# A change to a kernel

A Trainium2 kernel in raw Bass. Each change is traced through the code before it is run; then its result is given, and at the end why.

## The inputs

From the reference program:

~~~python
D_MODEL = 2048
BATCH = 1
SEQ = 512
DEPTH = 1
CHUNK = 64
Q_BLOCK = 128
D_MIX = D_MODEL
FOX_WIDTH = D_MIX // 2
GLA_WIDTH = D_MIX - FOX_WIDTH
FOX_HEAD_DIM = 128
FOX_HEADS = FOX_WIDTH // FOX_HEAD_DIM
GLA_HEADS = 4
GLA_DV = GLA_WIDTH // GLA_HEADS
GLA_DK = GLA_DV // 2
GLA_KEY_WIDTH = GLA_HEADS * GLA_DK
GLA_GATE_RANK = 16
GLA_GATE_TEMP = 16.0
D_FF = 4 * D_MODEL
N_MOD = 6
EPS = 1e-6
IN_SIZES = (FOX_WIDTH, FOX_WIDTH, FOX_WIDTH, FOX_HEADS,
            GLA_KEY_WIDTH, GLA_KEY_WIDTH, GLA_WIDTH, GLA_GATE_RANK, GLA_WIDTH)
IN_OFFSETS = tuple(int(o) for o in np.cumsum(IN_SIZES)[:-1])
D_IN_PROJ = int(sum(IN_SIZES))
kernel_name = "hymba_fox_gla_sandwich_adaln_block"
_drawn_inputs = setup_inputs
def setup_inputs(seed: int = 0) -> dict:
    key = jax.random.key(seed)
    ks = jax.random.split(key, 20)
    nrm = lambda k, shape, s: jax.random.normal(k, shape, jnp.float32) * s
    gain = lambda k, shape: 1.0 + nrm(k, shape, 0.02)
    L = DEPTH
    return {
        "x": nrm(ks[0], (BATCH, SEQ, D_MODEL), 1.0),
        "c": nrm(ks[1], (BATCH, D_MODEL), 1.0),
        "w_ada": nrm(ks[2], (L, D_MODEL, N_MOD * D_MODEL), 0.5 * D_MODEL ** -0.5),
        "b_ada": nrm(ks[3], (L, N_MOD * D_MODEL), 0.02),
        "g_pre_mix": gain(ks[4], (L, D_MODEL)),
        "g_post_mix": gain(ks[5], (L, D_MODEL)),
        "w_in": nrm(ks[6], (L, D_MODEL, D_IN_PROJ), D_MODEL ** -0.5),
        "b_fgate": 2.0 + nrm(ks[7], (L, FOX_HEADS), 0.1),
        "w_gla_a2": nrm(ks[8], (L, GLA_GATE_RANK, GLA_KEY_WIDTH), GLA_GATE_RANK ** -0.5),
        "b_gla_a2": nrm(ks[9], (L, GLA_KEY_WIDTH), 0.02),
        "g_fox_out": gain(ks[10], (L, FOX_HEADS, FOX_HEAD_DIM)),
        "g_gla_out": gain(ks[11], (L, GLA_HEADS, GLA_DV)),
        "w_out": nrm(ks[12], (L, D_MIX, D_MODEL), D_MIX ** -0.5),
        "g_pre_mlp": gain(ks[13], (L, D_MODEL)),
        "g_post_mlp": gain(ks[14], (L, D_MODEL)),
        "w_mlp_in": nrm(ks[15], (L, D_MODEL, D_FF), D_MODEL ** -0.5),
        "w_mlp_out": nrm(ks[16], (L, D_FF, D_MODEL), D_FF ** -0.5),
    }
def setup_inputs(seed=0):
    import zlib
    import numpy as np
    out = dict(_drawn_inputs(seed))
    spreads = {}
    factors = {'g_pre_mix': 6.624,
     'g_post_mix': 21.421,
     'b_fgate': 6.149,
     'b_gla_a2': 8.0,
     'g_fox_out': 200.0,
     'g_gla_out': 70.855,
     'g_pre_mlp': 84.828,
     'g_post_mlp': 106.097}
    for name, (base, spread) in spreads.items():
        noise = np.random.default_rng([zlib.crc32(name.encode()), seed]).standard_normal(out[name].shape)
        drawn = base * np.exp(spread * noise) if base else spread * noise
        out[name] = __import__('jax').numpy.asarray(drawn.astype(out[name].dtype))
    for name, factor in factors.items():
        out[name] = (out[name] * factor).astype(out[name].dtype)
    return out
~~~

## The kernel

This version passes the check below. Parts that the changes do not touch are left out, as marked.

~~~python
from contextlib import ExitStack
import numpy as np
import concourse.bass as bass
from concourse import mybir
F32 = mybir.dt.float32
F32R = mybir.dt.float32r
ALU = mybir.AluOpType
ACT = mybir.ActivationFunctionType
AX_X = mybir.AxisListType.X
P = 128
KIB = 1024
def build_block(nc, x, c, w_ada, b_ada, g_pre_mix, g_post_mix, w_in, b_fgate, w_gla_a2, b_gla_a2,
                g_fox_out, g_gla_out, w_out, g_pre_mlp, g_post_mlp, w_mlp_in, w_mlp_out, out):
    _, SEQ, D = x.shape
    KT = D // P
    TB = SEQ // P
    FOX_HEADS, FOX_DIM = g_fox_out.shape[1:]
    GLA_HEADS, GLA_DV = g_gla_out.shape[1:]
# ... lines 19 to 41 left out
    MM_G = KT // 2
# ... lines 43 to 47 left out
    M_OUT = GROUPS * MM_G
# ... lines 49 to 51 left out
    RAW_OUT = 16 * GROUP_DMAS * (GROUPS * MM_G // 2)
# ... lines 53 to 55 left out
    S_BLOCKS = KT // 4
    M_BLOCKS = 2 * S_BLOCKS
# ... lines 58 to 71 left out
    with ExitStack() as ctx:
        base = 16512
        R_A = base
        R_B = R_A + 64 * KIB
        R_C = R_B + 32 * KIB
        R_G = R_C + 48 * KIB
        R_T = R_G + 12 * KIB
        R_AD = R_G + 32 * KIB
        R_GG = R_AD + 16 * KIB
        R_K = R_GG + 8 * KIB
        def at(name, shape, offset, dt=F32):
            return nc.alloc_sbuf_tensor_at(name, shape, dt, offset=offset)
        in_hi = at("in_hi", [P, KT, SEQ], R_A, F32R)
        in_lo = at("in_lo", [P, KT, SEQ], R_A + 32 * KIB, F32R)
        in_tmp = at("in_tmp", [P, KT, SEQ], R_A + 32 * KIB)
        x_raw = at("x_raw", [P, TB, D], R_A + 32 * KIB)
        x_junk = at("x_junk", [P, D], R_A)
# ... lines 89 to 94 left out
        v_sum = at("v_sum", [P, 2, 1024], R_A)
        o_junk = at("o_junk", [P, 4, 512], R_A + 8 * KIB)
        y_t1 = at("y_t1", [P, 2, 4, 512], R_A + 16 * KIB)
        y_t2 = at("y_t2", [P, 2, 4, 512], R_A + 32 * KIB)
        RAW2_AT = (R_C + 32 * KIB, R_C + 40 * KIB, R_AD, R_AD + 8 * KIB, R_A + 56 * KIB)
        v_raw = [at(f"v_raw{s}", [P, 2, 1024], RAW2_AT[s]) for s in range(5)]
        v_op = [at(f"v_op{s}", [P, 2, 1024], R_C + 8 * KIB * s, F32R) for s in range(4)]
        w_raw = [at(f"w_raw{s}", [P, 2048], R_C + 8 * KIB * s) for s in range(2)]
        w_hi = [at(f"w_hi{s}", [P, 2048], R_C + 8 * KIB * (2 + s), F32R) for s in range(2)]
        w_lo = [at(f"w_lo{s}", [P, 2048], R_C + 8 * KIB * (4 + s), F32R) for s in range(2)]
# ... lines 105 to 114 stand in the diff
        rows_c = at("rows_c", [KT, P], R_B)
        rows_b = at("rows_b", [20, P], R_G + 16 * KIB + 512)
        wm_raw = at("wm_raw", [P, KT, 40], R_T + 8 * KIB)
        g_prod = at("g_prod", [P, KT, 40], R_G + 17 * KIB)
        g_sum = at("g_sum", [P, 40], R_T + 11 * KIB)
        g_col = at("g_col", [40, 1], R_T + 11 * KIB + 512)
        f_z = at("f_z", [40, SEQ], R_T + 4 * KIB)
        f_a = at("f_a", [40, SEQ], R_T + 6 * KIB)
        cumb = [at(f"cumb{n}", [P, SEQ], R_T + 2 * KIB * n) for n in range(2)]
        bias = at("bias", [P, SEQ], R_T + 4 * KIB)
        logit = at("logit", [P, SEQ], R_T + 6 * KIB)
        prob = at("prob", [P, SEQ], R_T + 8 * KIB)
        prob_t = at("prob_t", [P, SEQ], R_T + 10 * KIB)
        fv_tok = at("fv_tok", [P, 2, TB, P], R_T + 12 * KIB)
        f_o = at("f_o", [P, P], R_T + 16 * KIB)
        f_junk = at("f_junk", [P, P], R_T + 16 * KIB + 512)
        neg_max, row_max, row_sum, row_inv, f_ms, f_r = [
            at(name, [P, 8], R_T + 17 * KIB + 32 * n) for n, name in enumerate(
                ("neg_max", "row_max", "row_sum", "row_inv", "f_ms", "f_r"))]
        causal = at("causal", [P, P], R_T + 17 * KIB + 256)
        states = at("states", [P, NCH, GLA_DV], R_T)
        g_z = at("g_z", [P, SEQ], R_T)
        g_e = at("g_e", [P, SEQ], R_T + 2 * KIB)
        g_cum = at("g_cum", [P, NCH, CHUNK], R_T + 4 * KIB)
        g_dif = at("g_dif", [P, NCH, CHUNK], R_T + 6 * KIB)
        sig = grp[:, GV0:GV1 + 1, :]
        g_junk = at("g_junk", [P, GLA_DV], R_T + 4 * KIB)
        gv_tok = at("gv_tok", [P, TB, GLA_DV], R_T + 8 * KIB)
        kd_tok = at("kd_tok", [P, TB, P], R_T + 12 * KIB)
        g_o = at("g_o", [P, TB, GLA_DV], R_T + 14 * KIB)
        chunk_on = at("chunk_on", [P, SEQ], R_T + 18 * KIB)
# ... lines 146 to 151 left out
        gg = at("gg", [P, D], R_GG)
# ... lines 153 to 184 left out
        pair = [ctx.enter_context(nc.psum_tensor(f"pair{b}", [P, 2, 512], F32)) for b in range(4)]
        bank = [pair[b // 2][:, b % 2, :] for b in range(8)]
        BA, BB = bank[6], bank[7]
# ... lines 188 to 191 left out
        def sem(name):
            return ctx.enter_context(nc.semaphore(name))
# ... lines 194 to 204 left out
        xres_in = [sem(f"xres_in{t}") for t in range(TB)]
        x1_out = sem("x1_out")
        x1_in = [sem(f"x1_in{t}") for t in range(TB)]
        out_done = sem("out_done")
# ... lines 209 to 214 stand in the diff
        hi_done = sem("hi_done")
        lo_done = sem("lo_done")
        w_used = sem("w_used")
        tile_sum = sem("tile_sum")
# ... lines 219 to 318 left out
        def arrived_group(r, mm):
            return 16 * GROUP_DMAS * (r * (MM_G // 2) + mm // 2 + 1)
# ... lines 321 to 355 left out
        def raw_arrived(u, role):
            s = raw_at[u][role]
            return v_in[s], 32 * (raw_uses[s].index((u, role)) + 1)
# ... lines 359 to 362 left out
        def hid_arrived(o):
            q = hid_at[o]
            return hop_in[q], 32 * (hid_uses[q].index(o) + 1)
# ... lines 366 to 376 left out
        def out_psum(cg):
            return pair[(X, W)[cg // 2]][:, cg % 2, :]
        def quarters(dc):
            return y_t1[:, :, dc, :], y_t1[:, :, 2 + dc, :], y_t2[:, :, dc, :], y_t2[:, :, 2 + dc, :]
# ... lines 381 to 388 stand in the diff
            return r * (GLA_TILES - 1) + (FOX_GROUPS + b + 1)
        def group_view(t):
            return t[:, 0:2 * TILES * P].rearrange("p (k n) -> p k n", k=2)
        def gla_view(t):
            return group_view(t)[:, :, 0:GLA_TILES * P]
# ... lines 394 to 397 left out
        block = ctx.enter_context(nc.Block())
        @block.sync
        def _(sp):
# ... lines 401 to 403 left out
            def load_fox(r, mm, wait=True):
                if wait:
                    slot_free(r * MM_G + mm)
                dst = group_view(w_raw[mm % 2])
                for k in range(2):
                    src = w_in_t[:, 2 * mm + k, 0:3 * FOX_WIDTH].rearrange("p (s n) -> p s n", s=3)
                    to = dst[:, k, :].rearrange("p (s n) -> p s n", s=3)
                    for part in (slice(0, 2), slice(2, 3)):
                        sp.dma_start(to[:, part, :], src[:, part, bass.ds(r * 2 * P, 2 * P)])\
                            .then_inc(w_in_s[mm % 2], 16)
            def load_gla(h, mm):
                slot_free((FOX_GROUPS + h) * MM_G + mm)
                dst = group_view(w_raw[mm % 2])
# ... lines 417 to 423 left out
            def load_fill(u):
                for j in range(2):
                    sp.dma_start(fill_w[u][:, j, :, :], second_gates(2 * u + j)).then_inc(fill_in[u // 2], 16)
# ... lines 427 to 446 left out
            def load_m2(u, role):
# ... lines 448 to 450 left out
                for h, block in enumerate(blocks_of(unit_at[u][0])):
                    sp.dma_start(dst[:, h, :].rearrange("p (m n) -> p m n", m=2),
                                 w_m2_t[:, block, f_half, :, col:col + 512])\
                        .then_inc(v_in[raw_at[u][role]], 16)
            def load_hidden(o):
                q = hid_at[o]
                for h, block in enumerate(blocks_of(PAIR_OF[o // 7])):
                    src = hid_dram[block].rearrange("p (l s) n -> p l s n", l=2)[:, :, HID_SLOT[o % 7], :]
                    sp.dma_start(hid_part(hid_r[h], q).bitcast(F32), src).then_inc(hop_in[q], 16)
            def load_x1(role):
                t = ROLE_OF_T.index(role)
# ... lines 462 to 467 left out
            def load_f(f, i):
                sp.wait_ge(am_used, f * F_ITEMS + (F_USED + i - 1))
                for part, col in enumerate((SCALE_F, SHIFT_F)):
                    sp.dma_start(af_item[i % 2][:, :, part, :],
                                 w_ada_t[:, 2 * i:2 * i + 2, bass.ds(f * 512 + col, 512)]).then_inc(am_in[i % 2], 16)
            def load_g(h, i):
                sp.wait_ge(am_used, h * G_ITEMS + (G_USED + i - 1))
                for part in range(2):
                    k = 4 * i + 2 * part
                    sp.dma_start(ag_item[i % 2][:, 2 * part:2 * part + 2, :],
# ... lines 478 to 489 left out
            def load_am(n):
                if n >= 4:
                    sp.wait_ge(am_used, n - 3)
                block, i = divmod(n, 4)
                col = (SCALE_M, SHIFT_M)[block // S_BLOCKS] + block % S_BLOCKS * 512
# ... lines 495 to 500 left out
            def load_wm(u):
# ... lines 502 to 504 left out
                sp.dma_start(wm_raw[:, k, 0:RANK], w_in_t[:, k, GA_COL:GA_COL + RANK]).then_inc(fill_in[u // 2], 16)
                sp.dma_start(wm_raw[:, k, 32:32 + FOX_HEADS], w_in_t[:, k, FF_COL:FF_COL + FOX_HEADS])\
                    .then_inc(fill_in[u // 2], 16)
            sp.dma_start(rows_c[:, :], c[0:1, :].rearrange("o (k p) -> (o k) p", p=P)).then_inc(c_in, 16)
            for t in range(TB):
                load_x(t)
            for block in range(S_BLOCKS):
                for n in range(4 * block, 4 * block + 4):
                    load_am(n)
                for u in (2 * block, 2 * block + 1):
# ... lines 515 to 521 stand in the diff
                    load_fox(0, mm, wait=mm > 1)
            def load_cumb(f):
                sp.wait_ge(ev_act, 3 * f + 1)
                for n in range(2):
                    sp.dma_start(cumb[n][:, :], cum_dram[bass.ds(2 * f + n, 1), :].to_broadcast([P, SEQ]))\
# ... lines 527 to 529 left out
            with sp.Fori(1, FOX_GROUPS) as r:
                for mm in range(MM_G):
# ... lines 532 to 539 left out
            for mm in range(MM_G):
# ... lines 541 to 547 left out
            with sp.Fori(0, GLA_HEADS - 1) as h:
                for mm in range(MM_G):
# ... lines 550 to 646 left out
        def _(pe):
            def split_mm(dst, a, b, start, stop, onto=False):
                pe.matmul(dst, a[0], b[0], start=start, stop=False, skip_group_check=onto)
                pe.matmul(dst, a[0], b[1], start=False, stop=False, skip_group_check=onto)
                return pe.matmul(dst, a[1], b[0], start=False, stop=stop, skip_group_check=onto)
# ... lines 652 to 713 left out
            def fox_slot(s, f):
# ... lines 715 to 728 left out
                if s % 3 == 1 and 7 <= s <= 28:
# ... lines 730 to 734 left out
                    for t in range(i + 1):
                        last = pe.matmul(BB[:, 0:P], prob_t[:, t * P:t * P + P], fv_tok[:, j // TB, t, :],
# ... lines 737 to 741 left out
            def fox_out_transpose(f, j):
                pe.wait_ge(fox_norm, 8 * f + j + 1)
                return pe.transpose(BB[:, P:2 * P], f_o[:, :], ident[:, :])
            def gla_slot(s, h, last_head=False):
# ... lines 746 to 753 left out
                if s in (1, 3):
                    if s == 3:
                        pe.wait_ge(gla_v_tok, 2 * h + 1)
                    for t in range(TB):
                        last = pe.transpose(BB[:, t * P:t * P + P], grp[:, GV0 + s // 2, t * P:t * P + P], ident[:, :])
# ... lines 759 to 764 left out
                if s in (10, 13):
# ... lines 766 to 769 left out
                    for n in range(4):
                        t, rows = (n + 4 * (s == 13)) // 2, slice(CHUNK * (n % 2), CHUNK * (n % 2) + CHUNK)
                        last = pe.matmul((BA, BB)[n % 2][:, (n // 2) * GLA_DV:(n // 2 + 1) * GLA_DV],
                                         kd_tok[rows, t, :], gv_tok[rows, t, :], start=True, stop=True)
                    last.then_inc(gla_u, 1)
                if s in (16, 17):
                    if s == 16:
                        pe.wait_ge(gla_state, 2 * h + 2)
                    for n in range(4):
                        ch = n + 4 * (s == 17)
                        rows = slice(CHUNK * (n % 2), CHUNK * (n % 2) + CHUNK)
                        last = pe.matmul((BA, BB)[s - 16][rows, (n // 2) * GLA_DV:(n // 2 + 1) * GLA_DV],
# ... lines 782 to 784 left out
                if s in (23, 24):
# ... lines 786 to 788 left out
                    for t in range(TB):
                        last = pe.transpose((BA, BB)[half][:, t * P:t * P + P],
# ... lines 791 to 797 left out
            pe.transpose(BB[:, 0:KT], rows_c[:, :], ident[0:KT, 0:KT]).then_inc(c_steps, 1)
            pe.wait_ge(rows_in, 16 * 9)
            pe.transpose(bank[5][:, 0:6 * KT], rows_a[:, :], ident[0:6 * KT, 0:6 * KT])
            pe.transpose(bank[5][:, 128:148], rows_b[:, :], ident[0:20, 0:20]).then_inc(rows_steps, 1)
            for k in range(KT):
# ... lines 803 to 807 left out
                for t in range(TB):
                    last = pe.transpose(bank[k % TILES][:, t * P:t * P + P], x_raw[:, t, k * P:k * P + P], ident[:, :])
                last.then_inc(x_tr, 1)
            def sum_columns(block):
                pe.wait_ge(am_used, 4 * block + 4)
                if block:
                    pe.wait_ge(am_col, block)
                for j in range(4):
                    col = block // S_BLOCKS * 4 + j
                    last = pe.matmul(BA[:, col:col + 1], am_acc[block % 4][:, j * P:j * P + P], ones[:, 0:1],
                                     start=True, stop=True)
                last.then_inc(am_sum, 1)
# ... lines 820 to 839 stand in the diff
                    sum_columns(FOX_SUMS[s])
                if s == 30:
                    pe.wait_ge(g_ready, 1)
                    pe.matmul(BA[0:40, 8:9], g_sum[:, :], ones[:, 0:1], start=True, stop=True).then_inc(misc_sum, 1)
            group_steps(0, True, start_slot, TILES)
# ... lines 845 to 868 left out
            def x1_transpose(n):
# ... lines 870 to 878 left out
                for t in range(cols.start // P, cols.stop // P):
                    last = pe.transpose(bank[4 + n % 4][:, t * P:t * P + P], y[:, t, k * P:k * P + P], ident[:, :])
# ... lines 881 to 883 left out
            def out_steps(cg):
# ... lines 885 to 889 left out
                for k, t in steps:
# ... lines 891 to 912 left out
                    last = split_mm(bank[4 * (cg % 2) + t][:, :], (in_hi[:, k, cols], in_lo[:, k, cols]), (hi, lo),
# ... lines 914 to 918 left out
                    if cg == 1 and k == KT - 2 and t == 0:
                        pe.wait_ge(y_mul, TB)
                        g_rows(GLA_HEADS - 1, bank[3])
# ... lines 922 to 1024 left out
        def _(act):
            def split_hi(m, arrived, n, view=whole_view):
                act.wait_ge(w_in_s[n], arrived)
                act.wait_ge(w_used, m - 1)
                act.activation(view(w_hi[n]), view(w_raw[n]), ACT.Copy).then_inc(hi_done, 1)
# ... lines 1030 to 1037 left out
            def evict_gla(r):
                for b in range(0, GLA_TILES, 2):
                    if b < GLA_TILES - 1:
                        act.wait_ge(tile_sum, gla_tile_count(r, b))
                    else:
                        act.wait_ge(w_used, r * MM_G + MM_G)
                    act.activation(grp[:, b, :], bank[b][:, :], ACT.Copy).then_inc(ev_act, 1)
# ... lines 1045 to 1060 left out
            def fox_slot(s, f):
# ... lines 1062 to 1081 left out
                if s % 3 == 0 and 6 <= s <= 27:
# ... lines 1083 to 1087 left out
                    act.activation(prob_t[:, 0:n], BB[:, 0:n], ACT.Copy).then_inc(fox_p_tok, 1)
# ... lines 1089 to 1094 left out
            def gla_slot(s, h):
# ... lines 1096 to 1098 left out
                if s in (2, 4):
                    half = s // 2 - 1
                    act.wait_ge(gla_v_tr, 2 * h + s // 2)
                    act.activation(gv_tok[:, :, half * P:half * P + P],
                                   BB[:, :].rearrange("p (t d) -> p t d", t=TB), ACT.Copy).then_inc(gla_v_tok, 1)
# ... lines 1104 to 1112 left out
                if s == 9:
                    act.wait_ge(gla_k_tr, h + 1)
                    act.activation(kd_tok[:, :, :], BA[:, :].rearrange("p (t d) -> p t d", t=TB), ACT.Copy)\
                        .then_inc(gla_k_tok, 1)
                if s in (17, 18):
                    n = s - 17
                    act.wait_ge(gla_o, 2 * h + n + 1)
                    act.activation(g_o[:, 2 * n:2 * n + 2, :],
                                   (BA, BB)[n][:, :].rearrange("p (t d) -> p t d", t=2), ACT.Copy,
# ... lines 1122 to 1132 left out
            act.activation(c_act[:, :], BB[:, 0:KT], ACT.Exp, scale=-1.0).then_inc(c_steps, 1)
            act.wait_ge(c_steps, C_ACT)
            def scale_x(t):
                act.wait_ge(x_rstd, t + 1)
                act.activation(x_raw[:, t, :], x_raw[:, t, :], ACT.Copy, scale=rstd[:, t:t + 1]).then_inc(xn_ready, 1)
# ... lines 1138 to 1144 left out
            for k in range(KT):
                act.wait_ge(x_tr, k + 1)
                act.activation(xn_t[:, k, :], bank[k % TILES][:, :], ACT.Copy).then_inc(xt_act, 1)
            def fill_operand(k):
                act.wait_ge(am_col, k // 4 + 1)
                act.activation(in_tmp[:, k, :], xn_t[:, k, :], ACT.Copy, scale=mod_a[:, k:k + 1]).then_inc(fill_tmp, 1)
            def first_hi(m):
                act.wait_ge(w_in_s[m], arrived_group(0, m))
                act.wait_ge(fill_used, fill_read(4 * m + 1))
                act.activation(group_view(w_hi[m]), group_view(w_raw[m]), ACT.Copy).then_inc(hi_done, 1)
            def modulate(k):
                act.wait_ge(am_col, S_BLOCKS + k // 4 + 1)
                act.wait_ge(fill_used, fill_read(k // 2))
                act.activation(in_tmp[:, k, :], xn_t[:, k, :], ACT.Identity, scale=mod_a[:, k:k + 1],
                               bias=mod_b[:, k:k + 1]).then_inc(mod_tmp, 1)
# ... lines 1160 to 1171 stand in the diff
            modulate(1)
            for h in range(1, GLA_HEADS):
                park(h)
            for k in range(2, KT):
                modulate(k)
                if k % 2 and k < KT - 1:
                    split_hi((k + 1) // 2, arrived_group(0, (k + 1) // 2), (k + 1) // 2 % 2, group_view)
            split_hi(MM_G, arrived_group(1, 0), 0, group_view)
# ... lines 1180 to 1187 left out
            act.activation(cumq[:, :, :], BA[:, 0:TB * FOX_HEADS].rearrange("p (t h) -> p t h", t=TB), ACT.Copy)\
                .then_inc(fz_steps, 1)
            act.wait_ge(fz_steps, CUMQ_READY)
            def cat_half(k):
                if k < 12:
                    act.wait_ge(w_used, (GROUPS - 1) * MM_G + k // 2 + 1)
# ... lines 1194 to 1197 left out
                act.activation(in_hi[:, k, :], cat[:, k, :], ACT.Copy).then_inc(cat_hi, 1)
            CAT_AT = {4 * (k // 2 + 1) + 2 + k % 2: k for k in range(12)}
            def group(r, work, view, last=False):
                for s in range(4 * MM_G):
# ... lines 1202 to 1206 left out
            with act.Fori(1, FOX_GROUPS) as r:
                group(r, lambda s: fox_slot(s, r - 1), group_view)
# ... lines 1209 to 1234 left out
            def square_y(cg, t):
# ... lines 1236 to 1239 left out
                act.activation(y[:, t, cg * 512:cg * 512 + 512], bank[4 * (cg % 2) + t][:, :], ACT.Square,
# ... lines 1241 to 1262 left out
            def modulated_hi(n):
                cols, k = PIECES[n]
                act.wait_ge(mod_tmp, KT + n + 1)
                act.activation(in_hi[:, k, cols], in_tmp[:, k, cols], ACT.Copy).then_inc(mod_hi, 1)
# ... lines 1267 to 1299 left out
            def hidden(b):
# ... lines 1301 to 1318 left out
                act.activation(hr[:, 0:3, :], hf[:, 7:10, :], ACT.Copy).then_inc(h_hi, 1)
# ... lines 1320 to 1322 left out
                act.activation(hr[:, 3:7, :], hf[:, 10:14, :], ACT.Copy).then_inc(h_hi, 1)
# ... lines 1324 to 1359 left out
            def first_copy(p, quarter, done):
                act.wait_ge(v_used, product_end(p))
                act.activation(quarters(0)[quarter], pair[psum_of(0, p)][:, :, :], ACT.Copy).then_inc(done, 1)
            FIRST_COPY = {6: (P1, 0, ev_x), 7: (P3, 1, ev_w), 11: (P6, 2, ev_y), 13: (P7, 3, ev_q)}
            def square_out(k):
# ... lines 1365 to 1368 left out
                part = (y_t2, y_t1)[t // 2][:, t % 2, cg, :]
# ... lines 1370 to 1382 left out
            def split_operand(i):
# ... lines 1384 to 1392 left out
                act.activation(v_op[i % 4][:, 0, :], raw_of(u, p)[:, h, :], ACT.Copy).then_inc(v_hi, 1)
# ... lines 1394 to 1406 left out
            for cg in range(CG):
                act.wait_ge(o_pe, cg + 1)
                act.activation(v_raw[raw_at[UNITS][ROLE_OF_T[3]]][:, cg // 2, cg % 2 * 512:cg % 2 * 512 + 512],
                               out_psum(cg), ACT.Copy).then_inc(o_row, 1)
        @block.vector
        def _(dve):
            def split_lo(m, n, view=whole_view):
                dve.wait_ge(hi_done, m + 1)
                dve.wait_ge(w_used, m - 1)
                dve.tensor_tensor(view(w_lo[n]), view(w_raw[n]), view(w_hi[n]).bitcast(F32), ALU.subtract)\
                    .then_inc(lo_done, 1)
            def evict_fox(r, tiles):
                for b in tiles:
                    if b < TILES - 1:
                        dve.wait_ge(tile_sum, tile_count(r, b))
                    else:
                        dve.wait_ge(w_used, r * MM_G + MM_G)
# ... lines 1424 to 1426 left out
                    else:
                        dve.tensor_copy(grp[:, b, :], bank[b][:, :]).then_inc(ev_dve, 1)
            def evict_gla(r, h, tiles):
                for b in tiles:
# ... lines 1431 to 1434 left out
                    else:
                        dve.wait_ge(tile_sum, gla_tile_count(r, b))
                        dve.tensor_copy(grp[:, b, :], bank[b][:, :]).then_inc(ev_dve, 1)
# ... lines 1438 to 1494 left out
            def g_rows(h, src, rows):
                dve.wait_ge(am_sum, h + (G_COL + 1))
                dve.wait_ge(bg_in, 32 * (h + 1))
                part = gg[:, bass.ds(h * 512, 512)]
                dve.tensor_tensor(part, src[:, :], rows[:, 0, :], ALU.add)
                dve.drain()
                dve.tensor_tensor(part, part, rows[:, 1, :], ALU.mult).then_inc(am_col, 1)
            def gate_row(q, k, src):
                dve.wait_ge(bg_in, 32 * (GLA_HEADS + k + 1))
                dve.wait_ge(ada_sum, q + 1)
                part = gg[:, bass.ds(k * 2 * P, 2 * P)]
                dve.tensor_tensor(part, src[:, 0:2 * P], bg_bc[:, 0, :], ALU.add)
                dve.drain()
                dve.tensor_tensor(part, part, bg_bc[:, 1, :], ALU.mult).then_inc(ada_col, 1)
# ... lines 1509 to 1511 left out
            def fox_slot(s, f, gates=False):
# ... lines 1513 to 1527 left out
                if s % 3 == 1 and 7 <= s <= 28:
# ... lines 1529 to 1535 left out
                    dve.tensor_scalar(f_o[:, :], BB[:, 0:P], row_inv[:, j:j + 1], None, ALU.mult).then_inc(fox_out, 1)
# ... lines 1537 to 1561 left out
            def gla_slot(s, h, rows=None):
# ... lines 1563 to 1568 left out
                if s == 3:
# ... lines 1570 to 1575 left out
                    dve.tensor_tensor(g_dif[:, :, :], g_cum[:, :, CHUNK - 1:CHUNK].to_broadcast([P, NCH, CHUNK]),
                                      g_cum[:, :, :], ALU.subtract).then_inc(gla_cum, 1)
# ... lines 1578 to 1584 left out
                if s in SIG_AT:
                    dve.drain()
                    dve.reciprocal(sig[:, SIG_AT.index(s), :], sig[:, SIG_AT.index(s), :])
# ... lines 1588 to 1590 left out
                if s in (10, 13):
                    n0 = 4 * (s == 13)
                    dve.wait_ge(gla_u, 2 * h + 1 + (s == 13))
                    for n in range(n0, n0 + 4):
                        u = (BA, BB)[n % 2][:, (n - n0) // 2 * GLA_DV:((n - n0) // 2 + 1) * GLA_DV]
# ... lines 1596 to 1617 left out
                if s in (24, 25):
# ... lines 1619 to 1622 left out
                    dve.scalar_tensor_tensor(row, (BA, BB)[half][:, :], cols_b[:, bass.ds(h * 2 + (B_GGLA + half), 1)],
# ... lines 1624 to 1633 left out
            dve.tensor_tensor(c_act[:, :], c_act[:, :], BB[:, 0:KT], ALU.mult).then_inc(c_steps, 1)
            dve.drain()
            def add_am(n):
                block, i = divmod(n, 4)
                total = am_acc[block % 4][:, :]
                dve.wait_ge(am_in[n % 4], 32 * (n // 4 + 1))
                if i == 0 and block >= 4:
                    dve.wait_ge(am_sum, block - 3)
                for j in range(4):
                    item, c_k = am_item[n % 4][:, j, :], c_act[:, 4 * i + j:4 * i + j + 1]
                    if i or j:
                        dve.drain()
                        last = dve.scalar_tensor_tensor(total, item, c_k, total, ALU.mult, ALU.add)
                    else:
                        last = dve.tensor_scalar(total, item, c_k, None, ALU.mult)
                last.then_inc(am_used, 1)
# ... lines 1650 to 1653 left out
            dve.wait_ge(rows_steps, ROWS_TR)
            dve.tensor_copy(cols_a[:, :], bank[5][:, 0:6 * KT])
            dve.tensor_copy(cols_b[:, :], bank[5][:, 128:148])
            dve.drain()
# ... lines 1658 to 1663 stand in the diff
                dve.tensor_tensor(group_view(w_lo[m]), group_view(w_raw[m]), group_view(w_hi[m]).bitcast(F32),
                                  ALU.subtract).then_inc(lo_done, 1)
            def mod_columns(block):
                k0 = block % S_BLOCKS * 4
# ... lines 1668 to 1670 left out
                dve.wait_ge(am_sum, block + 1)
                if block < S_BLOCKS:
# ... lines 1673 to 1676 left out
                    dve.tensor_tensor(mod_b[:, k], BA[:, 4:8], col(C_SHM), ALU.add).then_inc(am_col, 1)
            def add_items(first, end):
                for n in range(first, end):
                    add_am(n)
# ... lines 1681 to 1710 stand in the diff
            dve.tensor_tensor(g_prod[:, :, :], wm_raw[:, :, :],
                              mod_b[:, :].rearrange("p (k o) -> p k o", o=1).to_broadcast([P, KT, 40]), ALU.mult)
            dve.drain()
            dve.tensor_reduce(g_sum[:, :], g_prod[:, :, :].rearrange("p k n -> p n k"), AX_X, ALU.add)\
                .then_inc(g_ready, 1)
            dve.memset(gr_acc[:, :], 0.0)
            split_lo(MM_G, 0, group_view)
# ... lines 1718 to 1721 left out
            dve.tensor_scalar(f_z[32:40, :], BB[32:40, :], g_col[32:40, 0:1], None, ALU.add)
            dve.tensor_scalar(ga_t[:, :], BB[0:RANK, :], g_col[0:RANK, 0:1], None, ALU.add)
# ... lines 1724 to 1728 left out
            dve.scalar_tensor_tensor(f_a[32:40, :], f_z[32:40, :], 0.0, f_a[32:40, :], ALU.min, ALU.subtract)
# ... lines 1730 to 1734 left out
            def cat_half(k):
                dve.wait_ge(cat_hi, k + 1)
                dve.tensor_tensor(in_lo[:, k, :], cat[:, k, :], in_hi[:, k, :].bitcast(F32),
                                  ALU.subtract).then_inc(cat_lo, 1)
            CAT_AT = {4 * (k // 2 + 1) + 2 + k % 2: k for k in range(12)}
            def group(r, work, view, last=False):
                for s in range(4 * MM_G):
# ... lines 1742 to 1744 left out
                    if s % 4 == 0 and (s // 4 + 1 < MM_G or not last):
                        split_lo(r * MM_G + (s // 4 + 1), (s // 4 + 1) % 2, view)
            with dve.Fori(1, FOX_GROUPS) as r:
                group(r, lambda s: fox_slot(s, r - 1), group_view)
# ... lines 1749 to 1751 left out
            def gla_group(h, last=False):
                group(h + (FOX_GROUPS + 1), lambda s: gla_slot(s, h, ag_bc), gla_view, last)
                if last:
                    split_lo(M_OUT, 0)
# ... lines 1756 to 1762 left out
            for s in range(2 * KT):
                gla_slot(s, GLA_HEADS - 1)
                if s % 8 == 3 and s // 8 + 1 < MM_O:
                    split_lo(M_OUT + s // 8 + 1, (s // 8 + 1) % 2)
# ... lines 1767 to 1769 left out
            def gain_y(cg, t):
                dve.wait_ge(y_sq, cg * TB + t + 1)
                cols = slice(cg * 512, cg * 512 + 512)
                dve.tensor_tensor(y[:, t, cols], bank[4 * (cg % 2) + t][:, :], gg[:, cols], ALU.mult).then_inc(y_mul, 1)
# ... lines 1774 to 1777 left out
            for cg in range(CG):
                if cg:
                    for mm in range(2, MM_O):
                        split_lo(M_OUT + cg * MM_O + mm, mm % 2)
# ... lines 1782 to 1785 left out
                if cg < CG - 1:
                    split_lo(M_OUT + cg * MM_O + MM_O, 0)
                    if cg == 1:
                        g_rows(GLA_HEADS - 1, bank[3], ag_bc_last)
# ... lines 1790 to 1793 left out
                    split_lo(M_OUT + cg * MM_O + MM_O + 1, 1)
# ... lines 1795 to 1802 left out
            def piece_lo(n):
                cols, k = PIECES[n]
                dve.wait_ge(mod_hi, KT + n + 1)
                dve.tensor_tensor(in_lo[:, k, cols], in_tmp[:, k, cols], in_hi[:, k, cols].bitcast(F32),
                                  ALU.subtract).then_inc(mod_lo, 1)
# ... lines 1808 to 1856 left out
            def hidden(b):
# ... lines 1858 to 1864 left out
                dve.tensor_tensor(hf[:, 13, :], hf[:, 9, :], hf[:, 11, :], ALU.subtract).then_inc(h_comb, 1)
                dve.wait_ge(h_comb, b + 1)
                for part, (a, z) in enumerate(((0, 3), (3, 7))):
                    dve.wait_ge(h_hi, 2 * b + part + 1)
                    dve.tensor_tensor(hr[:, 7 + a:7 + z, :], hf[:, 7 + a:7 + z, :], hr[:, a:z, :].bitcast(F32),
                                      ALU.subtract).then_inc(h_lo, 1)
# ... lines 1871 to 1887 left out
            def split_operand(i):
# ... lines 1889 to 1891 left out
                dve.tensor_tensor(v_op[i % 4][:, 1, :], raw_of(u, p)[:, h, :],
                                  v_op[i % 4][:, 0, :].bitcast(F32), ALU.subtract).then_inc(v_lo, 1)
            def b12_sums(u, third):
                q = raw_at[u]
                if third:
# ... lines 1897 to 1899 left out
                    dve.tensor_tensor(v_raw[q[B12]][:, :, :], v_raw[q[B22]][:, :, :], v_raw[q[B12]][:, :, :],
                                      ALU.subtract).then_inc(t_dve, 1)
                else:
# ... lines 1903 to 1905 left out
                    dve.tensor_tensor(v_raw[q[B11]][:, :, :], v_raw[q[B11]][:, :, :], v_raw[q[B12]][:, :, :],
                                      ALU.subtract).then_inc(t_dve, 1)
# ... lines 1908 to 1964 left out
            for i in range(len(halves)):
# ... lines 1966 to 1981 left out
                if i == 10:
                    b21 = v_raw[raw_at[0][B21]][:, :, :]
                    dve.wait_ge(v_lo, product_end(P2))
                    dve.tensor_tensor(b21, b21, v_sum[:, :, :], ALU.subtract).then_inc(t_pool, 1)
# ... lines 1986 to 1994 left out
            def gain(part, cg):
                columns = gg[:, cg * 512:cg * 512 + 512].rearrange("p (o n) -> p o n", o=1).to_broadcast([P, 2, 512])
                dve.tensor_tensor(part, part, columns, ALU.mult)
# ... lines 1998 to 2007 left out
            def out_row(t, parts):
# ... lines 2009 to 2011 left out
                for part in range(parts):
                    cols = slice(part * D // parts, (part + 1) * D // parts)
# ... lines 2014 to 2036 left out
        @block.gpsimd
        def _(pool):
# ... lines 2039 to 2053 left out
            pool.memset(wm_raw[:, :, :], 0.0).then_inc(wm_zero, 1)
# ... lines 2055 to 2061 left out
            pool.memset(chunk_on[:, :].rearrange("p (n c) -> p n c", c=CHUNK)[:, :, 0:1], 0.0).then_inc(consts, 1)
            for t in range(TB):
                pool.wait_ge(x_ss, t + 1)
                inverse_root(rstd[:, t:t + 1], ms[:, t:t + 1], ss[:, t:t + 1], D).then_inc(x_rstd, 1)
            def modulated_lo(k):
# ... lines 2067 to 2072 stand in the diff
                if t < TB - 1:
                    pool.wait_ge(x1_ss, t + 1)
                inverse_root(rstd[:, 4 + t:5 + t], ms[:, 4 + t:5 + t], ss_x[:, n:n + 1], D).then_inc(x1_rstd, 1)
            def fox(f):
                for s in range(32):
# ... lines 2078 to 2107 left out
            def b22_sums(u):
# ... lines 2109 to 2122 left out
                for h in range(2):
                    for m in range(2):
                        cols = slice(m * 512, m * 512 + 512)
                        b21 = v_raw[q[B21]][:, h, cols]
                        last = pool.tensor_tensor(b21, b21, v_sum[:, h, cols], ALU.subtract)
# ... lines 2128 to 2160 left out
~~~

## The check

Each version is built for the chip and then run in the instruction-level simulator with its race detector on. The run must end, and the outputs must be finite and agree with the reference within bounds. A version can fail by a data race, a semaphore race, a deadlock, NaN or inf, wrong values, a read of memory that it has not written, or a refusal by the build. The simulator fills memory that was never written with NaN and refuses most reads of bytes that still belong to an earlier tile.

## Change 1, to the kernel above

~~~diff
--- before.py
+++ after.py
@@ -105,10 +105,12 @@
         grp = at("grp", [P, TILES, SEQ], R_G)
         y = at("y", [P, TB, D], R_G)
         am_item = [at(f"am_item{s}", [P, 4, 512], (R_AD, R_AD + 8 * KIB, R_G, R_G + 8 * KIB)[s]) for s in range(4)]
-        am_acc = [at(f"am_acc{s}", [P, 512], (R_T + 12 * KIB, R_T + 14 * KIB, R_A + 28 * KIB, R_A + 30 * KIB)[s])
+        am_acc = [at(f"am_acc{s}", [P, 512], (R_T + 12 * KIB, R_T + 14 * KIB, R_T, R_T + 2 * KIB)[s])
                   for s in range(4)]
         FILL_AT = (R_C + 16 * KIB, R_C + 32 * KIB, R_C + 24 * KIB, R_C + 40 * KIB)
         fill_w = [at(f"fill_w{u}", [P, 2, GLA_HEADS, P], FILL_AT[u // 2] + 4 * KIB * (u % 2)) for u in range(MM_G)]
+        fill_hi = [at(f"fill_hi{n}", [P, 2, GLA_HEADS, P], R_GG + 4 * KIB * n, F32R) for n in range(2)]
+        fill_lo = [at(f"fill_lo{u}", [P, 2, GLA_HEADS, P], FILL_AT[u // 2] + 4 * KIB * (u % 2), F32R) for u in range(MM_G)]
         gr_item = at("gr_item", [P, 4, GLA_HEADS * P], R_B + 16 * KIB)
         gr_acc = at("gr_acc", [P, GLA_HEADS * P], R_B + 26 * KIB)
         rows_a = at("rows_a", [6 * KT, P], R_G + 16 * KIB)
@@ -209,6 +211,9 @@
         fill_in = [sem(f"fill_in{b}") for b in range(S_BLOCKS)]
         fill_tmp = sem("fill_tmp")
         fill_used = sem("fill_used")
+        fill_halves = sem("fill_halves")
+        fill_w_lo = sem("fill_w_lo")
+        fill_x_lo = sem("fill_x_lo")
         fill_park = sem("fill_park")
         gr_in = sem("gr_in")
         gr_used = sem("gr_used")
@@ -381,8 +386,14 @@
         PIECES = [(slice(h * HALF, (h + 1) * HALF), k) for h in range(2) for k in range(KT // 2)]
         PIECES += [(slice(0, SEQ), k) for k in range(KT // 2, KT)]
         N_PIECES, SECOND, N_SECOND = len(PIECES), KT // 2, KT
+        SPLIT_UNITS = (1, 3, 5, 7)
+        def gates_read(block):
+            return 3 * block + 1
         def fill_read(u):
-            return u + 1 if u < MM_G - 1 else MM_G + GLA_HEADS
+            return gates_read(u // 2) + 1 + u % 2 if u < MM_G - 1 else FILL_TILE + GLA_HEADS - 1
+        FILL_TILE = gates_read(S_BLOCKS - 1) + 2
+        def halves_of(i, part):
+            return 3 * i + part + 1
         def tile_count(r, b):
             return r * (TILES - 1) + b + 1
         def gla_tile_count(r, b):
@@ -515,7 +526,7 @@
                     load_fill(u)
                     load_wm(u)
             sp.dma_start(b_fg[32:40, :], b_fgate.rearrange("o h -> h o")).then_inc(bfg_in, 16)
-            FOX_AFTER = {18: (0,), 19: (1,), 25: (2,), 28: (3, 4), 30: (5,), 31: (6, 7)}
+            FOX_AFTER = {18: (0,), 20: (1,), 25: (2,), 26: (3,), 27: (4,), 30: (5,), 31: (6, 7)}
             for n in range(16, 32):
                 load_am(n)
                 for mm in FOX_AFTER.get(n, ()):
@@ -820,20 +831,35 @@
             sum_columns(0)
             pe.wait_ge(xt_act, KT)
             FILL_SUMS = {3: 1, 7: 2, 11: 3, 14: S_BLOCKS}
-            for k in range(KT):
-                if k in FILL_SUMS:
-                    sum_columns(FILL_SUMS[k])
-                if k % 4 == 0:
-                    pe.wait_ge(fill_in[k // 4], 128)
-                pe.wait_ge(fill_tmp, k + 1)
-                for h in range(GLA_HEADS):
-                    last = pe.matmul(bank[h][:, :], fill_w[k // 2][:, k % 2, h, :], in_tmp[:, k, :],
-                                     start=(k == 0), stop=(k == KT - 1))
-                    if k == KT - 1:
-                        last.then_inc(fill_used, 1)
-                last = pe.matmul(BB[0:40, :], wm_raw[:, k, :], in_tmp[:, k, :], start=(k == 0), stop=(k == KT - 1))
-                if k % 2:
+            def fill_unit(u):
+                split = u in SPLIT_UNITS
+                if split:
+                    i = SPLIT_UNITS.index(u)
+                    pe.wait_ge(fill_w_lo, i + 1)
+                for k in (2 * u, 2 * u + 1):
+                    if k in FILL_SUMS:
+                        sum_columns(FILL_SUMS[k])
+                    if split:
+                        pe.wait_ge(fill_x_lo, 2 * i + k % 2 + 1)
+                    for h in range(GLA_HEADS):
+                        if split:
+                            last = split_mm(bank[h][:, :], (fill_hi[i % 2][:, k % 2, h, :], fill_lo[u][:, k % 2, h, :]),
+                                            (in_hi[:, k, :], in_lo[:, k, :]), k == 0, k == KT - 1)
+                        else:
+                            last = pe.matmul(bank[h][:, :], fill_w[u][:, k % 2, h, :], in_tmp[:, k, :],
+                                             start=(k == 0), stop=(k == KT - 1))
+                        if k == KT - 1:
+                            last.then_inc(fill_used, 1)
+                if u < MM_G - 1:
                     last.then_inc(fill_used, 1)
+            for block in range(S_BLOCKS):
+                pe.wait_ge(fill_in[block], 128)
+                for k in range(4 * block, 4 * block + 4):
+                    pe.wait_ge(fill_tmp, k + 1)
+                    last = pe.matmul(BB[0:40, :], wm_raw[:, k, :], in_tmp[:, k, :], start=(k == 0), stop=(k == KT - 1))
+                last.then_inc(fill_used, 1)
+                fill_unit(2 * block)
+                fill_unit(2 * block + 1)
             FOX_SUMS = {4: S_BLOCKS + 1, 12: S_BLOCKS + 2, 20: S_BLOCKS + 3}
             def start_slot(s):
                 if s in FOX_SUMS:
@@ -1160,12 +1186,24 @@
                 act.wait_ge(mod_tmp, k + 1)
                 act.activation(in_hi[:, k, :], in_tmp[:, k, :], ACT.Copy).then_inc(mod_hi, 1)
             def park(h):
-                act.wait_ge(fill_used, MM_G + h)
+                act.wait_ge(fill_used, FILL_TILE + h)
                 act.activation(gg[:, h * 512:h * 512 + 512], bank[h][:, :], ACT.Copy).then_inc(fill_park, 1)
-            for k in range(KT):
-                if k == 12:
-                    first_hi(0)
-                fill_operand(k)
+            def fill_w_hi(i):
+                u = SPLIT_UNITS[i]
+                act.wait_ge(fill_in[u // 2], 128)
+                if i > 1:
+                    act.wait_ge(fill_used, fill_read(SPLIT_UNITS[i - 2]))
+                act.activation(fill_hi[i % 2][:, :, :, :], fill_w[u][:, :, :, :], ACT.Copy).then_inc(fill_halves, 1)
+            def fill_x_hi(k):
+                act.wait_ge(fill_tmp, k + 1)
+                act.activation(in_hi[:, k, :], in_tmp[:, k, :], ACT.Copy).then_inc(fill_halves, 1)
+            for block in range(S_BLOCKS):
+                fill_w_hi(block)
+                for k in range(4 * block, 4 * block + 4):
+                    fill_operand(k)
+                for k in (4 * block + 2, 4 * block + 3):
+                    fill_x_hi(k)
+            first_hi(0)
             first_hi(1)
             modulate(0)
             park(0)
@@ -1658,6 +1696,11 @@
             for col in (C_SCM, C_SCF):
                 last = dve.tensor_scalar(cols_a[:, col:col + KT], cols_a[:, col:col + KT], 1.0, None, ALU.add)
             last.then_inc(rows_steps, 1)
+            def fill_lo_of(u):
+                i = SPLIT_UNITS.index(u)
+                dve.wait_ge(fill_halves, halves_of(i, 0))
+                dve.tensor_tensor(fill_lo[u][:, :, :, :], fill_w[u][:, :, :, :], fill_hi[i % 2][:, :, :, :].bitcast(F32),
+                                  ALU.subtract).then_inc(fill_w_lo, 1)
             def first_lo(m):
                 dve.wait_ge(hi_done, m + 1)
                 dve.wait_ge(fill_used, fill_read(4 * m + 3))
@@ -1681,30 +1724,35 @@
             scale_x(1)
             add_items(0, 4)
             mod_columns(0)
+            fill_lo_of(1)
             add_items(4, 8)
             mod_columns(1)
-            add_items(8, 13)
+            add_items(8, 11)
+            fill_lo_of(3)
+            add_items(11, 13)
             mod_columns(2)
-            add_items(13, 18)
+            add_items(13, 15)
+            fill_lo_of(5)
+            add_items(15, 17)
+            fill_lo_of(7)
             mod_columns(3)
-            add_items(18, 20)
+            add_items(17, 21)
             first_lo(0)
-            add_am(20)
             mod_columns(S_BLOCKS)
             add_items(21, 24)
             first_lo(1)
-            add_items(24, 26)
+            add_am(24)
             mod_columns(S_BLOCKS + 1)
+            add_am(25)
+            split_lo(2, 0, group_view)
             add_am(26)
-            split_lo(2, 0, group_view)
             split_lo(3, 1, group_view)
             add_items(27, 29)
             mod_columns(S_BLOCKS + 2)
             add_am(29)
             split_lo(4, 0, group_view)
-            add_am(30)
+            add_items(30, 32)
             split_lo(5, 1, group_view)
-            add_am(31)
             mod_columns(S_BLOCKS + 3)
             split_lo(6, 0, group_view)
             split_lo(7, 1, group_view)
@@ -2067,6 +2115,16 @@
                 pool.wait_ge(mod_hi, k + 1)
                 pool.tensor_tensor(in_lo[:, k, :], in_tmp[:, k, :], in_hi[:, k, :].bitcast(F32),
                                    ALU.subtract).then_inc(mod_lo, 1)
+            def fill_x_low(i, j):
+                k = 2 * SPLIT_UNITS[i] + j
+                pool.wait_ge(fill_halves, halves_of(i, 1 + j))
+                if j == 0:
+                    pool.wait_ge(fill_used, gates_read(k // 4))
+                pool.tensor_tensor(in_lo[:, k, :], in_tmp[:, k, :], in_hi[:, k, :].bitcast(F32),
+                                   ALU.subtract).then_inc(fill_x_lo, 1)
+            for i in range(len(SPLIT_UNITS)):
+                for j in range(2):
+                    fill_x_low(i, j)
             for k in range(KT):
                 modulated_lo(k)
             def x1_root(t, n):
~~~

### Trace

1. The hunks in order.
 - `am_acc` slots 2 and 3 move from `R_A + 28 KIB` and `R_A + 30 KIB` to `R_T` and `R_T + 2 KIB`.
 - `fill_hi` (F32R, `R_GG`) and `fill_lo` (F32R, over `fill_w`) appear.
 - Semaphores `fill_halves`, `fill_w_lo` and `fill_x_lo` appear.
 - The helpers `gates_read`, `fill_read`, `FILL_TILE` and `halves_of` set new counts on `fill_used` and `fill_halves`.
 - SP: `FOX_AFTER` is re-timed.
 - PE: the fill loop is recast into a gate pass per block (`BB[0:40]`) and `fill_unit` (banks 0 to 3), split for units 1, 3, 5 and 7.
 - ACT: `park` waits on `FILL_TILE + h`; `fill_w_hi` and `fill_x_hi` are added; `first_hi(0)` moves to the end.
 - DVE: `fill_lo_of` is added and the `add_items` order changes.
 - Pool: `fill_x_low` is added ahead of `modulated_lo`.

2. Counts on `fill_used`. Each block posts one for the gates and one for unit 2b. Unit 2b+1 posts one too, except unit 7, which posts four by head. Block 0 gives 1, 2, 3, and block 3 gives 10, 11, then 12 to 15. `gates_read(3)` is 10, and `fill_read(6)` is 10+1+0 = 11. `FILL_TILE` is 12, which is head 0, and `fill_read(7)` is 12+4-1 = 15. `park(3)` waits for 15. All agree.

3. Counts on `fill_halves`. ACT posts the weight half, then two operand halves per block: 1, 2, 3 for i=0 and 10, 11, 12 for i=3. `halves_of(0,0)`=1, `halves_of(0,1)`=2 and `halves_of(3,2)`=12. They match, and every increment comes from ACT.

4. Does `in_lo` overwrite `in_tmp` too early? Both lie at `R_A + 32 KIB`, so `fill_x_low` is in place. The gate matmul also reads `in_tmp[:, k, :]`. Pool waits `gates_read(k // 4)` at j=0: for k=2 this is 1, posted after the gates of k=0 to 3. The split unit then reads only `in_hi` and `in_lo`. ACT's own read is covered by `fill_halves`. The later rewrite by `modulate(k)` waits `fill_read(k // 2)`. This closes.

5. `fill_hi[i % 2]`, 4 KiB each, fills `R_GG` to `R_GG + 8 KIB`. Reuse at i=2 waits `fill_read(1)` = 3, the end of unit 1. DVE's read of the slot preceded that through `fill_w_lo`. The later `gg` write in `park(0)` covers 2 KiB of `fill_hi[0]`, last read by unit 5, and waits for 12. `park(2)` and `park(3)` cover `fill_hi[1]`, which is last read by unit 7. `park(2)` waits only for 14, while head 3's matmuls may still read `fill_hi[1][:, 1, 3, :]`, bytes 3584 to 4095 of the slot. `park(2)` writes bytes 0 to 2047 of that slot. Only `park(3)` reaches bytes 2048 to 4095, and it waits for 15. This closes exactly.

6. Can the new order lock up? PE unit 1 waits `fill_w_lo` 1. DVE issues `fill_lo_of(1)` after `mod_columns(0)`, needing only `fill_w_hi(0)`, the first item of ACT's block loop. At k=3 PE runs `sum_columns(1)`, which needs `am_used` 8, after that point on DVE. Unit 3 needs `fill_lo_of(3)`, reached after add 10, before `mod_columns(2)`. Its `sum_columns(2)` at k=7 needs `am_used` 12, reached by add 11. Unit 5's sum needs 16 and DVE reaches it in `add_items(15, 17)` after `fill_lo_of(5)`. Unit 7 needs `fill_lo_of(7)`, and its `sum_columns(4)` at k=14 needs 20, reached in `add_items(17, 21)`. No cycle is visible.

7. The moved accumulators. `R_T = R_G + 12 * KIB`, so `am_acc[2]` occupies `R_G + 12 KIB` to `R_G + 14 KIB`, and `am_acc[3]` occupies `R_G + 14 KIB` to `R_G + 16 KIB`. Who else holds those bytes while `add_am` runs? `am_item` slot 3 is `[P, 4, 512]` F32 at `R_G + 8 * KIB`. It takes 4×512×4 = 8192 bytes, so it spans `R_G + 8 KIB` to `R_G + 16 KIB`. Its plane j=2 is exactly `am_acc[2]`, and plane j=3 is exactly `am_acc[3]`.

8. Does timing keep them apart? Block 0 uses `am_acc[0]` at `R_T + 12 KIB`, and block 1 uses `am_acc[1]`; both are clear of slot 3. Block 2 is n=8 to 11 with `total = am_acc[2]`. `load_am(n)` carries `sp.wait_ge(am_used, n - 3)`, so load 11 waits for 8, satisfied when item 7 is consumed. `add_am(8)` waits `am_in[0]` for 32·3 = 96, which says nothing of load 11. It then writes `am_acc[2]` with `tensor_scalar` and accumulates into it. The destination lines of `load_am` are left out, but `add_am` reads `am_item[n % 4][:, j, :]` after `am_in[n % 4]`, so item 11 must be brought into slot 3.

9. Is there an indirect order between load 11 and `add_am(8)`, (9) or (10)? Load 11 is enabled by `am_used` 8. Those adds happen after value 8, and they wait for loads 8, 9 and 10 only, on `am_in[0]`, `[1]` and `[2]`. `mod_columns(1)` between adds 7 and 8 waits for a PE sum, and `fill_lo_of(3)` waits for ACT; neither waits for load 11. The DMA write of slot 3 and the DVE writes of `am_acc[2]` therefore have no ordering edge. The Trainium skill's DMA page makes the completion semaphore the ordering available to the author, and the first wait for load 11 is in `add_am(11)`.

10. Values fall too. After load 11 lands, `add_am(11)` reads plane j=2 as `item` while it is also `total`. Either the partial sum of n=8 to 10 is replaced by raw weights, or the item is corrupted. The scale columns of block 2 would be wrong on any schedule.

11. The same pattern recurs. Load 15 waits for `am_used` 12, while `sum_columns(2)` on PE reads `am_acc[2]` after that same 12, unordered with the DMA. Block 3 accumulates in `am_acc[3]`, plane j=3 of slot 3, while load 15 is outstanding. Blocks 6 and 7 repeat it with loads 27 and 31.

12. Remaining places. `in_hi[:, 14:16, :]` covers `R_A + 28 KIB` to `R_A + 32 KIB`, the bytes that the accumulators vacated. The `fill_lo` bytes are written by `fill_lo_of` before PE's `fill_w_lo` wait passes. Operand kinds are F32R halves written by ACT, DVE and Pool in SBUF, with matched shapes.

13. Forecast. Counts, in-place splits and queue order hold. The overlap of `am_acc[2]` and `am_acc[3]` with `am_item[3]` leaves a DMA write and DVE writes to the same SBUF bytes unordered, first around load 11 and `add_am(8)`. Wrong values would follow, but with the race detector on, the unordered pair should be met first.

Verdict before the run: it fails with a data race (chance of passing: 3 in 100).

### Result

The version read memory that it had not written, or went out of bounds.

~~~text
RuntimeError: Attempt to read data for sbuf tensor am_acc2_88 (id: 45) accessed memory that's potentially conflicting with
  - am_item3_85 (line 83, 
~~~

## Trying a fix

Steps 7 and 8 found it: `am_acc2` in the message is slot 2 at `R_T`, inside `am_item3`; slot 3 shares the fault. The message is cut after `line 83`. Slot 2 needs bytes untouched until block 6 is summed, slot 3 until block 7 is summed: `R_A + 24 KIB` and `R_A + 26 KIB`.

~~~diff
--- before.py
+++ after.py
@@ -106,5 +106,5 @@
         y = at("y", [P, TB, D], R_G)
         am_item = [at(f"am_item{s}", [P, 4, 512], (R_AD, R_AD + 8 * KIB, R_G, R_G + 8 * KIB)[s]) for s in range(4)]
-        am_acc = [at(f"am_acc{s}", [P, 512], (R_T + 12 * KIB, R_T + 14 * KIB, R_T, R_T + 2 * KIB)[s])
+        am_acc = [at(f"am_acc{s}", [P, 512], (R_T + 12 * KIB, R_T + 14 * KIB, R_A + 24 * KIB, R_A + 26 * KIB)[s])
                   for s in range(4)]
         FILL_AT = (R_C + 16 * KIB, R_C + 32 * KIB, R_C + 24 * KIB, R_C + 40 * KIB)
~~~

The new bytes are `in_hi` planes 12 and 13. The split units write only planes 2, 3, 6, 7, 10, 11, 14 and 15. Planes 12 and 13 are first written after `modulate(12)`, which waits for `am_col` 8 and so for the last column sum. A left-out tensor in these bytes, or a lockup that the early stop hid, remains possible; the counts make both unlikely. Chance of passing: 85 in 100.

The patched version passed the check.

The pass confirms that separating the accumulators from `am_item[3]` cures the fault. It keeps every other line of the change and adds no wait. Only slot 3 needs its bytes until block 7 is summed. Slot 2 is last summed for block 6, so it alone could also take plane 8, since `modulate(8)` waits for block 6 (not run). That `R_A + 24 KIB` and `R_A + 26 KIB` hold nothing else live at that time in the left-out lines was a guess; the simulator run met no conflict there, and no chip run was made.

## Why change 1 failed

The deciding rule is the check's own: it refuses most reads of bytes under one name while they still belong to another tensor that wrote them last. Before the change the accumulators lay at `R_A + 28 KIB` and `R_A + 30 KIB`, clear of every item slot, and `in_hi` reached those bytes only once the sums were done.

A chip would be harmed: by the address arithmetic, weights and sums overwrite each other (not run).

The trace in hindsight. Steps 7 to 10 reached the true cause, with the right bytes and counts. Step 13 went wrong: "with the race detector on, the unordered pair should be met first". It assumed, untested, that the race report would precede the refusal of a read. `add_am(11)` uses `am_item[n % 4][:, j, :]` and `total` together, and at j=2 they are the same bytes, so one of the two names must be stale whichever write came last. That refusal needs no particular schedule and should have been forecast beside the race; step 10 had the fact but turned it into wrong values.

Step 11's repeats, loads 15, 27 and 31, come from the same overlap. The patched version has none of them, since both accumulators leave the item slot. Step 12 looked at the vacated planes 14 and 15 of `in_hi`, but did not note that the split units leave planes 12 and 13 unwritten.

To carry over. When a buffer is moved to a fixed offset, expand the region bases to a common one and compare byte ranges with every buffer live at that time. If two live names share bytes and one instruction reads the same bytes under both names, forecast the refused read under this checker, and not only a race.
